# A change to a kernel

A Trainium2 kernel in raw Bass. Each change is traced through the code before it is run; then its result is given, and at the end why.

## The inputs

From the reference program:

~~~python
D_MODEL = 1024
BATCH = 1
SEQ = 2048
DEPTH = 1
MIX_WIDTH = D_MODEL
GLA_HEADS = 4
GLA_DV = (MIX_WIDTH // 2) // GLA_HEADS
GLA_DK = GLA_DV // 2
GLA_GATE_RANK = 16
GLA_GATE_NORM = 16.0
GLA_CHUNK = 16
RET_HEADS = 4
RET_DK = (MIX_WIDTH // 2) // RET_HEADS
RET_DV = RET_DK
RET_CHUNK = 128
ROPE_BASE = 10000.0
N_EXPERTS = 32
TOP_K = 4
D_EXPERT = D_MODEL
SWIGLU_LIMIT = 7.0
SWIGLU_ALPHA = 1.702
EPS = 1e-6
GLA_QK = GLA_HEADS * GLA_DK
GLA_VW = GLA_HEADS * GLA_DV
RET_QK = RET_HEADS * RET_DK
RET_VW = RET_HEADS * RET_DV
MIX_IN = 2 * GLA_QK + 2 * GLA_VW + GLA_GATE_RANK + 2 * RET_QK + 2 * RET_VW
kernel_name = 'hymba_gla_retnet_moe_adaln'
_drawn_inputs = setup_inputs
def setup_inputs(seed: int = 0) -> dict:
    key = jax.random.key(seed)
    ks = jax.random.split(key, 24)
    f32 = jnp.float32
    L, D, E, F = DEPTH, D_MODEL, N_EXPERTS, D_EXPERT
    nrm = lambda k, shape, fan: jax.random.normal(k, shape, f32) * (fan ** -0.5)
    x = jax.random.normal(ks[0], (BATCH, SEQ, D), f32)
    c = jax.random.normal(ks[1], (BATCH, D), f32)
    positions = (jnp.arange(SEQ, dtype=jnp.int32)[None, :]
                 + jax.random.randint(ks[2], (BATCH, 1), 0, 1024, dtype=jnp.int32))
    return {
        'x': x,
        'c': c,
        'positions': positions,
        'w_ada': nrm(ks[3], (L, D, 6 * D), D),
        'b_ada': 0.02 * jax.random.normal(ks[4], (L, 6 * D), f32),
        'norm1': 1.0 + 0.05 * jax.random.normal(ks[5], (L, D), f32),
        'w_in': nrm(ks[6], (L, D, MIX_IN), D),
        'w_gk2': nrm(ks[7], (L, GLA_GATE_RANK, GLA_QK), GLA_GATE_RANK),
        'b_gk': 0.1 * jax.random.normal(ks[8], (L, GLA_QK), f32),
        'gla_onorm': 1.0 + 0.05 * jax.random.normal(ks[9], (L, GLA_DV), f32),
        'ret_onorm': 1.0 + 0.05 * jax.random.normal(ks[10], (L, RET_DV), f32),
        'w_out': nrm(ks[11], (L, MIX_WIDTH, D), MIX_WIDTH),
        'norm2': 1.0 + 0.05 * jax.random.normal(ks[12], (L, D), f32),
        'w_router': nrm(ks[13], (L, D, E), D),
        'b_router': 0.01 * jax.random.normal(ks[14], (L, E), f32),
        'w_gu': nrm(ks[15], (L, E, D, 2 * F), D),
        'b_gu': 0.02 * jax.random.normal(ks[16], (L, E, 2 * F), f32),
        'w_down': nrm(ks[17], (L, E, F, D), F),
        'b_down': 0.02 * jax.random.normal(ks[18], (L, E, D), f32),
        'norm_f': 1.0 + 0.05 * jax.random.normal(ks[19], (D,), f32),
    }
def setup_inputs(seed=0):
    import zlib
    import numpy as np
    out = dict(_drawn_inputs(seed))
    spreads = {}
    factors = {'b_router': 2.673, 'b_gu': 6.905, 'b_down': 8.0}
    for name, (base, spread) in spreads.items():
        noise = np.random.default_rng([zlib.crc32(name.encode()), seed]).standard_normal(out[name].shape)
        drawn = base * np.exp(spread * noise) if base else spread * noise
        out[name] = __import__('jax').numpy.asarray(drawn.astype(out[name].dtype))
    for name, factor in factors.items():
        out[name] = (out[name] * factor).astype(out[name].dtype)
    return out
~~~

## The kernel

This version passes the check below. Parts that the changes do not touch are left out, as marked.

~~~python
from contextlib import ExitStack
import numpy as np
import concourse.bass as bass
from concourse import mybir
P = 128
F32 = mybir.dt.float32
F32R = mybir.dt.float32r
I32 = mybir.dt.int32
ALU = mybir.AluOpType
ACT = mybir.ActivationFunctionType
AX_X = mybir.AxisListType.X
D = 1024
S = 2048
NT = S // P
KD = D // P
N = 512
EPS = 1e-6
GH, GDK, GDV, RANK = 4, 64, 128, 16
RH, RDK = 4, 128
# ... lines 20 to 27 left out
E = 32
# ... lines 29 to 33 left out
ROWS = S + P
PLACES = E * NT
NG = (S * TOPK - E) // (GT * P) + E
# ... lines 37 to 39 left out
FIELDS = 7
# ... lines 41 to 44 left out
class Kit:
    def __init__(self, nc, ctx, phase):
        self.nc, self.ctx, self.phase, self.signals = nc, ctx, phase, []
    def sb(self, name, shape, dt=F32):
        return self.ctx.enter_context(self.nc.sbuf_tensor(f"{self.phase}_{name}", shape, dt))
    def ps(self, name, shape):
        return self.ctx.enter_context(self.nc.psum_tensor(f"{self.phase}_bank_{name}", shape, F32))
    def sem(self, name):
        self.signals.append(self.nc.alloc_semaphore(f"{self.phase}_{name}"))
        return self.signals[-1]
    def sems(self, names):
        return [self.sem(n) for n in names.split()]
    def clear_sems(self):
        self.nc.clear_and_free_semaphores(self.signals)
        self.nc.all_engine_barrier()
class Steps:
    def __init__(self, eng, sem, per_turn=0):
        self.eng, self.sem, self.per_turn, self.base, self.n = eng, sem, per_turn, 0, 0
    def turn(self, i):
        self.base, self.n = i * self.per_turn, 0
    def __call__(self, ins, wait=True):
        ins.then_inc(self.sem, 1)
        self.n += 1
        if wait:
            self.eng.wait_ge(self.sem, self.base + self.n)
    def check(self):
        assert self.n == self.per_turn, (self.n, self.per_turn)
# ... lines 72 to 83 left out
def is_tile(i, n):
    return isinstance(i, int) and i == n
# ... lines 86 to 94 left out
def expert_piece(A, expert, n):
    c, rows = n // PIECES, slice(n % PIECES * SK, (n % PIECES + 1) * SK)
    w, col = (A["w_gu"], (c % 2) * D + (c // 2) * N) if c < 4 else (A["w_down"], (c - 4) * N)
    return w.rearrange("o e (s p) n -> p (o e) s n", p=P)[:, bass.ds(expert, 1), rows, col:col + N]
def row(ap, n=P):
    return ap.rearrange("o n -> (o n)").partition_broadcast(n)
def constants():
# ... lines 102 to 110 left out
    parts["number"] = p[:, None]
# ... lines 112 to 130 left out
GAMMA_TILE = [float(np.exp(P * np.log(1.0 - 2.0 ** (-5.0 - h)))) for h in range(RH)]
def modulation_programs(nc, k, A, keep):
# ... lines 133 to 138 left out
    rows, ROW = k.sb("rows", [P // 2, 2 * D]), 32
    b, norm1_row = rows[0:1], rows[ROW:ROW + 1, 0:D]
    norm1 = k.sb("norm1", [P, D])
    total = k.sb("w_sum", [P, N])
    squares = k.sb("squares", [P, D], mybir.dt.bfloat16)
# ... lines 144 to 154 left out
    w_in = [[k.sem(f"w_in{n}{half}") for half in range(2)] for n in range(FIRST)]
    w_dram = rows_of(A["w_ada"])
    ones, ident = keep["const"]("ones"), keep["const"]("ident")
    def sync(sp):
# ... lines 159 to 166 left out
        col = w_in_column(0)
        for half, landed in enumerate(keep["raw_first"][0:2]):
            rows = slice(half * HK, (half + 1) * HK)
            sp.dma_start(keep["w_raw"][:, 0, rows], rows_of(A["w_in"])[:, rows, col:col + N]).then_inc(landed, 16)
        col = w_in_column(1)
        sp.dma_start(keep["w_raw"][:, 1], rows_of(A["w_in"])[:, :, col:col + N]).then_inc(keep["raw_first"][2], 16)
    def scalar(act):
        act.dma_start(norm1_row, A["norm1"][0:1, :]).then_inc(row_in, 16)
        act.dma_start(b, A["b_ada"][:, 0:2 * D]).then_inc(b_in, 16)
# ... lines 176 to 190 left out
        nc.scalar.activation(rs[:], ssq[:], ACT.Sqrt, scale=1.0 / D, bias=keep["const"]("eps")).then_inc(root_done, 1)
# ... lines 192 to 241 left out
    def tensor(pe):
# ... lines 243 to 248 left out
        nc.tensor.matmul(turned[:], ones[ROW:ROW + 1, :], norm1_row[:, N:D], start=True, stop=True).then_inc(spread_done, 1)
# ... lines 250 to 262 left out
def projection_programs(nc, k, A, keep):
# ... lines 264 to 271 left out
    at = keep["home"] = {"mod": nc.sbuf_base - 4 * (PIECES * N + 2 * N), "stage": nc.sbuf_base}
    stage = k.sb("stage", [P, 2, N])
    at["cross"] = nc.sbuf_base
    cross = k.sb("cross", [P, N])
    squares = cross[:].bitcast(mybir.dt.bfloat16)
    glr_stage, glr_out = k.sb("glr_stage", [2 * RANK, N]), k.sem("glr_out")
# ... lines 278 to 281 left out
    if gap:
        k.sb("apart", [P, gap // 4])
    at["w_hi"] = nc.sbuf_base
    whi, wlo = (k.sb(n, [P, 2, KD, N], F32R) for n in ("w_hi", "w_lo"))
    at["w_lo"], at["end"] = at["w_hi"] + 8 * KD * N, nc.sbuf_base
# ... lines 287 to 289 left out
    sum_done = k.sem("sum_done")
    x_half, root_done, mod_over = keep["x_half"], keep["root_done"], keep["mod_over"]
    t_half = k.sem("t_half")
# ... lines 293 to 295 left out
    turns = cross[:].rearrange("p (t d) -> p t d", t=HT)
# ... lines 297 to 299 left out
    zero_set = k.sem("zero_set")
    TWO_PI = 2 * np.pi
    c1 = float(np.float32(np.floor(TWO_PI * 2 ** 5) / 2 ** 5))
    c2 = float(np.float32(np.floor((TWO_PI - c1) * 2 ** 14) / 2 ** 14))
    c3 = float(np.float32(TWO_PI - c1 - c2))
    MAGIC = 12582912.0
    most = float(np.float32(3.1415925))
    piece_in = [k.sem(f"piece_in{s}") for s in range(PIECES)]
# ... lines 308 to 319 left out
    out_done = [k.sem(f"out_done{s}") for s in range(2)]
# ... lines 321 to 332 left out
    def gpsimd(pool):
# ... lines 334 to 337 left out
        def load_w(half, c):
            g = half * NC_IN + c
            pool.wait_ge(wlo_done, (g - 1) * QUARTERS)
            col = w_in_column(c)
            pool.dma_start(raw[:, g % 2], w_t[:, :, col:col + N]).then_inc(raw_in[g % 2], 16)
# ... lines 343 to 363 left out
        for half in range(2):
# ... lines 365 to 371 left out
            if half == 0:
# ... lines 373 to 376 left out
                pool.dma_start(keep["h2"][S:ROWS, :].rearrange("r (a n) -> r a n", n=P),
                               zeros.to_broadcast([P, D // P, P])).then_inc(keep["zero_out"], 16)
                for y in keep["y"]:
                    pool.dma_start(y[S:ROWS, :].rearrange("r (a n) -> r a n", n=P),
                                   zeros.to_broadcast([P, N // P, P])).then_inc(keep["zero_out"], 16)
# ... lines 382 to 388 left out
    def scalar(act):
# ... lines 390 to 402 left out
        def square(half, i):
# ... lines 404 to 408 left out
            nc.scalar.activation(rs[:, i % 2:i % 2 + 1], ssq[:, i % 2:i % 2 + 1], ACT.Sqrt, scale=1.0 / D,
# ... lines 410 to 488 left out
    def vector(dve):
# ... lines 490 to 517 left out
        def angles(n):
# ... lines 519 to 521 left out
            if n == 1:
                dve.wait_ge(pos_turned, 1)
                angle(nc.vector.tensor_copy(pos[:], mod_ps[:, 0:NT]))
                angle(nc.vector.tensor_tensor(red[:], pos[:].unsqueeze(2).to_broadcast([P, NT, HALF]),
                                              inv_freq[:].unsqueeze(1).to_broadcast([P, NT, HALF]), ALU.mult))
# ... lines 527 to 534 left out
            if n in (4, 5):
                angle(nc.vector.tensor_scalar(wr, r, float(np.pi / 2), None, ALU.add))
                angle(nc.vector.tensor_scalar(turns, wr, float(np.pi), -TWO_PI, ALU.is_gt, ALU.mult))
# ... lines 538 to 550 left out
        for half in range(2):
# ... lines 552 to 577 left out
            def rotate(c, i):
                st = stage[:, i % 2].rearrange("p (h a d) -> p h a d", h=RH, a=2)
                x1x2 = cross[:].rearrange("p (h a d) -> p h a d", h=RH, a=2)
                at = bass.ds(half * HT + i, 1)
                sin, cos = (keep[n][:, at].to_broadcast([P, RH, RDK // 2]) for n in ("sin", "cos"))
# ... lines 583 to 592 left out
            def center(c, i):
# ... lines 594 to 598 left out
                nc.vector.tensor_tensor(st, st, total.unsqueeze(2).to_broadcast([P, RH, RDK]),
# ... lines 600 to 625 left out
            mm = nc.tensor.transpose(tp[:, 0, s], x[:, 0, s * P:(s + 1) * P], keep["const"]("ident"))
# ... lines 627 to 642 left out
                mm = nc.tensor.transpose(tp[:, i % 2, s], x[:, i % 2, s * P:(s + 1) * P], keep["const"]("ident"))
# ... lines 644 to 674 left out
                        nc.tensor.transpose(mod_ps[:, 0:NT], pos_row, keep["const"]("ident")[0:NT, 0:NT]
                                            ).then_inc(pos_turned, 1)
# ... lines 677 to 679 left out
                        nc.tensor.matmul(mod_ps[:], keep["const"]("ones"), mod_sum[:], start=True,
                                         stop=True).then_inc(mod_full, 1)
# ... lines 682 to 691 left out
def entry_programs(nc, k, A, keep):
    keep["root_done"], keep["mod_over"], keep["pos_in"] = k.sems("root_done mod_over pos_in")
    keep["raw_first"], keep["x_first"] = k.sems("raw_first0 raw_first1 raw_first2"), k.sems("x_first0 x_first1")
    keep["x_half"] = [[k.sem(f"x_half{i}{half}") for half in range(2)] for i in range(2)]
    with ExitStack() as ctx:
        km = Kit(nc, ctx, "mod")
        modulation = modulation_programs(nc, km, A, keep)
        keep["small_bytes"] = 4 * (4 * P + KD // 2 * P + 2 * D + D + N + D // 2)
    k.signals += km.signals
    sync, gpsimd, scalar, vector, tensor, tensor_counts = projection_programs(nc, k, A, keep)
    return modulation, (sync, scalar, vector, tensor), gpsimd, tensor_counts
def mixer_programs(nc, k, A, keep):
# ... lines 704 to 709 left out
    MOST_EXP = float(np.exp(80.0))
    GV, GG, RK, RV, RG = (n * N for n in range(5))
    home = keep["home"]
    def up_to(name, where):
        room = home[where] - nc.sbuf_base
        assert room >= 0 and room % 4 == 0, (name, room)
        if room:
            k.sb(name, [P, room // 4])
# ... lines 718 to 726 left out
    up_to("behind_stage", "cross")
    early = k.sb("early", [P, 2, 3 * N])
    glr_t, glr = k.sb("glr_t", [2 * RANK + 1, S + P]), k.sb("glr", [2 * RANK + 1, P])
    own_const = k.sb("const", [P, sum(w for _, w in CONST_AT.values()) - FROM])
    home["w_hi1"], home["w_lo1"] = home["w_hi"] + 4 * KD * N, home["w_lo"] + 4 * KD * N
    up_to("behind_w_hi0", "w_hi1")
    rqT, rkT = (k.sb(n, [P, 2, RH, P]) for n in ("rqT", "rkT"))
    kup, sg, sr = k.sb("kup", [P, 2, GH * GDK]), k.sb("sg", [P, GH, P]), k.sb("sr", [P, RH, P])
# ... lines 735 to 740 left out
    oc, o_out = k.sb("oc", [P, 2, 8, GDV]), k.sb("o_out", [P, 2, D])
    w_out = keep["raw"]
    w_hi, w_lo = keep["split"][:, 0:2], keep["split"][:, 2:4]
    g1 = w_lo[:, 1, KD - 2:KD].bitcast(F32)
    w_out_in, g1_in, w_gated, w_hi_done, w_lo_done = k.sems("w_out_in g1_in w_gated w_hi_done w_lo_done")
    was = keep["from_projection"]
    w_next_in, w_rest_in = k.sems("w_next_in w_rest_in")
    early_first = [k.sem(f"early_first{s}") for s in range(2)]
    def early_landed(eng, u, j):
        if isinstance(j, int) and j == 0:
            eng.wait_ge(early_first[u], 32)
        else:
            eng.wait_ge(early_in[u], j * 32)
    chunk_over = keep["tiles_over"](keep["chunks"] - 1)
    all_over = keep["tiles_over"](keep["chunks"])
    b_run, b_gT, b_q, b_k, b_gs, b_sc, b_go, b_ro = (k.ps(n, [P, N]) for n in "run gT q k gs sc go ro".split())
    b_z, b_gu, b_ru = b_run, b_gs, b_sc
    names = ("glr z az az_e ln la run bs d exps gT qk rt rqT kup gs sg rs sr go ro gu ru gS rR og sqg orr red lnv r8 out").split()
    ev = {n: k.sem("ev_" + n) for n in names}
    glr_in, glr_set, setup_dma, pool_set, wait_carrier = k.sems("glr_in glr_set setup_dma pool_set wait_carrier")
# ... lines 761 to 767 stand in the diff
        at, width = CONST_AT[name]
        return keep["const"](name) if at < CONST_SHARED else own_const[:, at - FROM:at - FROM + width]
    def heads(ap, n):
        return ap.rearrange("p (h d) -> p h d", h=n)
    def has(i, ahead):
        return not (isinstance(i, int) and i + ahead >= NT)
    def sync(sp):
        for u in range(2):
            sp.sem_inc(o_done[u], 16)
        def load_early(t, u):
            for n in ("rt", "gT", "kup"):
                sp.wait_ge(ev[n], t + 1)
            sp.sem_inc(wait_carrier, 1)
            sp.dma_start(early[:, u, 0:N], proj_t[:, bass.ds(t, 1), 0:N]).then_inc(early_in[u], 16)
            sp.dma_start(early[:, u, N:3 * N], proj_t[:, bass.ds(t, 1), C_RQ:C_RQ + 2 * N]).then_inc(early_in[u], 16)
        def load_values(t, u):
            for n in ("gu", "ru"):
                sp.wait_ge(ev[n], t + 1)
            sp.sem_inc(wait_carrier, 1)
            sp.dma_start(late[:, u, GV:GV + N], proj_t[:, bass.ds(t, 1), C_GV:C_GV + N]).then_inc(values_in[u], 16)
            sp.dma_start(late[:, u, RK:RK + 2 * N], proj_t[:, bass.ds(t, 1), C_RK:C_RK + 2 * N]).then_inc(values_in[u], 16)
        def load_gates(t, u):
            sp.wait_ge(ev["out"], t + 1)
            sp.sem_inc(wait_carrier, 1)
            sp.dma_start(late[:, u, GG:GG + N], proj_t[:, bass.ds(t, 1), C_GG:C_GG + N]).then_inc(gates_in[u], 16)
            sp.dma_start(late[:, u, RG:RG + N], proj_t[:, bass.ds(t, 1), C_RG:C_RG + N]).then_inc(gates_in[u], 16)
        def store(t, u):
            sp.wait_ge(ev["out"], t + 3)
            sp.sem_inc(wait_carrier, 1)
            sp.dma_start(o_t[:, bass.ds(t + 1, 1)], o_out[:, u]).then_inc(o_done[u], 16)
        sp.wait_ge(was["mm_done"], all_over)
        load_values(0, 0)
        load_gates(0, 0)
        sp.dma_start(g1, keep["mods"][:, 0].rearrange("p (c n) -> p c n", c=2)).then_inc(g1_in, 16)
        for s, n in ((0, "gla_onorm"), (1, "ret_onorm")):
            sp.dma_start(o_norm[:, s:s + 1], A[n].rearrange("o d -> d o"),
                         allow_slow_non_contiguous=True).then_inc(w_out_in, 16)
        def load_w_out(c, first, last, landed):
            for n in range(2):
# ... lines 807 to 813 stand in the diff
                load_early(i + 2, u)
            if not is_tile(i, 0):
                store(i - 1, 1 - u)
            if has(i, 1):
                load_gates(i + 1, 1 - u)
            if is_tile(i, 0):
                load_w_out(0, 1, GH, w_next_in)
            if is_tile(i, 1):
                load_w_out(1, 0, GH, w_rest_in)
        for s in range(2):
# ... lines 824 to 831 stand in the diff
        pool.sem_inc(w_rest_in, 1)
        pool.wait_ge(was["mm_done"], chunk_over)
        pool.wait_ge(was["post_done"], keep["posts"])
        pool.wait_ge(was["glr_out"], 5 * 16)
        pool.dma_start(glr_t[0:2 * RANK, 0:S], keep["glr"]).then_inc(glr_in, 16)
        for part in range(2):
            pool.dma_start(wgk[part * RANK:(part + 1) * RANK, :],
                           A["w_gk2"].rearrange("o r n -> (o r) n")).then_inc(setup_dma, 16)
        pool.dma_start(wgk[2 * RANK:2 * RANK + 1, :], A["b_gk"]).then_inc(setup_dma, 16)
        pool.dma_start(own_const[:], A["const"][:, FROM:]).then_inc(setup_dma, 16)
        for u in range(2):
            pool.wait_ge(was["out_done"][u], (NC_IN * NT // 4 + 1) * 16)
        for u in range(2):
            pool.dma_start(early[:, u, 0:N], proj_t[:, u:u + 1, 0:N]).then_inc(early_first[u], 16)
            pool.dma_start(early[:, u, N:3 * N], proj_t[:, u:u + 1, C_RQ:C_RQ + 2 * N]).then_inc(early_first[u], 16)
        nc.gpsimd.memset(qt[:], 0.0).then_inc(pool_set, 1)
        def low_rank(t):
            pool.wait_ge(ev["z"], t + 2)
            nc.gpsimd.tensor_copy(glr[:], glr_t[:, bass.ds(t * P, P)]).then_inc(ev["glr"], 1)
        def k_up(t, u, j):
# ... lines 852 to 854 left out
            nc.gpsimd.tensor_tensor(kup[:, u], early[:, u, C_GK:C_GK + GH * GDK], eb[:, u, 2 * P:4 * P],
                                    ALU.mult).then_inc(ev["kup"], 1)
# ... lines 857 to 880 left out
    def scalar_ahead(act):
# ... lines 882 to 894 left out
        def exps(t, u):
# ... lines 896 to 899 left out
            act.wait_ge(ev["kup"], t + 1)
# ... lines 901 to 903 left out
        def turned(t, u):
            act.wait_ge(ev["rt"], t + 3)
# ... lines 906 to 931 left out
        def step(i, u, j):
            if has(i, 1):
                exps(i + 1, 1 - u)
            if not is_tile(i, 0):
# ... lines 936 to 970 left out
    def vector(dve):
        dve.wait_ge(was["mm_done"], chunk_over)
        nc.vector.memset(glr_t[2 * RANK:, :], 1.0).then_inc(glr_set, 1)
        nc.vector.memset(glr_t[0:2 * RANK, S:], 0.0).then_inc(glr_set, 1)
# ... lines 975 to 981 left out
        def differences(t):
# ... lines 983 to 986 left out
            nc.vector.tensor_tensor(dq[:], sub, sub[:, :, SUB // 2 - 1:SUB // 2].to_broadcast([P, 2 * NSUB, SUB]),
                                    ALU.subtract)
            bp = b2.rearrange("p (a t) -> p a t", a=PAIR)
            for c in range(NSUB):
                ref = c * SUB + SUB // 2 - 1
                ins = nc.vector.tensor_tensor(dk[:, :, kfrom[c]:kfrom[c] + kcols[c]], bp[:, :, 0:kcols[c]],
                                              bp[:, :, ref:ref + 1].to_broadcast([P, PAIR, kcols[c]]), ALU.subtract)
            ins.then_inc(ev["d"], 1)
        def decayed(t, u):
            dve.wait_ge(ev["exps"], t + 3)
            dve.wait_ge(ev["gT"], t + 3)
# ... lines 998 to 1014 left out
        def output(t, u, j):
            dve.wait_ge(ev["r8"], t + 3)
            dve.wait_ge(gates_in[u], (j + 1) * 32)
            dve.wait_ge(o_done[u], (j + 1) * 16)
# ... lines 1019 to 1024 left out
        def step(i, u, j):
# ... lines 1026 to 1028 left out
            for c in range(NSUB):
                cols = slice(c * SUB, (c + 1) * SUB)
                ins = nc.vector.tensor_tensor(
                    sg[0:kcols[c], :, cols], heads(b_gs[:], GH)[0:kcols[c], :, cols],
                    const("causal_scaled")[0:kcols[c], cols].unsqueeze(1).to_broadcast([kcols[c], GH, SUB]), ALU.mult)
# ... lines 1034 to 1041 left out
            if not is_tile(i, 0):
# ... lines 1043 to 1063 left out
            if not is_tile(i, 0):
# ... lines 1065 to 1082 left out
    def tensor_ahead(pe):
# ... lines 1084 to 1095 left out
        def gla_turn(t, u, j):
            early_landed(pe, u, j)
            pe.wait_ge(ev["qk"], t + 2)
            for c in range(4):
                mm = nc.tensor.transpose(b_gT[:, c * P:(c + 1) * P], early[:, u, c * P:(c + 1) * P], ident)
            mm.then_inc(ev["gT"], 1)
        def ret_turn(t, u):
            pe.wait_ge(ev["rqT"], t + 2)
            for h in range(RH):
                nc.tensor.transpose(b_q[:, h * P:(h + 1) * P], early[:, u, N + h * P:N + (h + 1) * P], ident)
            for h in range(RH):
                mm = nc.tensor.transpose(b_k[:, h * P:(h + 1) * P], early[:, u, 2 * N + h * P:2 * N + (h + 1) * P], ident)
            mm.then_inc(ev["rt"], 1)
        def step(i, u, j):
# ... lines 1110 to 1147 left out
            pe.wait_ge(ev["kup"], now)
            for c in range(PAIR):
                mm = nc.tensor.matmul(b_gu[:, c * 2 * GDV:(c + 1) * 2 * GDV], kup[:, u, c * P:(c + 1) * P],
# ... lines 1151 to 1186 left out
            mixer[1](pool)
        @block.scalar
        def _(act):
            keep["mixer_act"], rest = mixer[2](act)
            modulation[1](act)
            projection[1](act)
            rest(act)
        @block.vector
        def _(dve):
            modulation[2](dve)
            projection[2](dve)
            mixer[3](dve)
        @block.tensor
        def _(pe):
            keep["mixer_pe"], rest = mixer[4](pe)
            pe_counts(pe)
            modulation[3](pe)
            projection[3](pe)
            rest(pe)
# ... lines 1206 to 1217 stand in the diff
    w_hi, w_lo = keep["split"][:, 0:2], keep["split"][:, 2:4]
    raw, first = pieces_of(keep["raw"]), keep["first"]
    wr = k.sb("w_router", [P, KD, E])
# ... lines 1221 to 1227 stand in the diff
    norm2, bd, g2 = h2, yi[0:3 * E, 1], x2[0:3 * E, 1]
    empty = yi[:, 0].bitcast(I32).rearrange("p (q c) -> p q c", c=2)
    squares = over[:].rearrange("p e t -> p (e t)").bitcast(mybir.dt.bfloat16)
    h2T = k.sb("h2T", [P, KD, P])
    ssq, lnv, rs = (k.sb(n, [P, 1]) for n in ("ssq", "lnv", "rs"))
    lg, lr, ex, W, key, kf, rkf = (k.sb(n, [P, E]) for n in "lg lr ex W key kf rkf".split())
    mask = k.sb("mask", [P, E], F32R)
    before_r, ones_r = (first[:, 1, 0, part * P:(part + 1) * P] for part in range(2))
    best, top = k.sb("best", [P, 8]), k.sb("top", [P, 8])
    neg, den = k.sb("neg", [P, 1]), k.sb("den", [P, 1])
    ri, ra, rb = (k.sb(n, [P, E], I32) for n in ("ri", "ra", "rb"))
    wj, idx, rec = k.sb("wj", [P, TOPK]), k.sb("idx", [P, 2, TOPK], I32), k.sb("rec", [P, 2, TOPK, 2], I32)
    W3, wT = k.sb("W_split", [P, 3, E], F32R), k.sb("wT", [3 * E, P], F32R)
    sm, wt = k.ps("sm", [P, N]), k.ps("wt", [P, N])
    keep["fields"] = wt[0:1, 0:FIELDS * (NG + 2)]
    acc, tp, tq = k.ps("acc", [P, 2, N]), k.ps("tp", [P, KD, P]), k.ps("tq", [P, KD, P])
    names = ("x2a rkr t1 ohi olo mma mm x2 sq lnv rs h2 t2 h2t lg lgs ex W mask rk wt wtc bd yi rec stored").split()
    ev = {n: k.sem("ev_" + n) for n in names}
    setup_dma, pool_set, dve_step, h2_out, place_out, empty_set, empty_out = k.sems(
        "setup_dma pool_set dve_step h2_out place_out empty_set empty_out")
    y_out = [k.sem(f"y_out{s}") for s in range(2)]
    rows_left, table_step = keep["rows_left"], keep["table_step"]
    rank_const = k.sem("rank_const")
# ... lines 1251 to 1257 stand in the diff
    h2_t = keep["h2"].rearrange("(t p) n -> p t n", p=P)
    y_t = [y.rearrange("(t p) n -> p t n", p=P) for y in keep["y"]]
    NOWHERE = 3.0e38
    def sync(sp):
        def load_o(i, u):
            sp.wait_ge(ev["t1"], i + 1)
            sp.dma_start(o[:, u], o_t[:, bass.ds(i + 1, 1)]).then_inc(o_in[u], 16)
        def load_x(i, u):
# ... lines 1266 to 1272 stand in the diff
            sp.dma_start(bd[part * E:(part + 1) * E, :], A["b_down"].rearrange("o e d -> (o e) d")).then_inc(setup_dma, 16)
        for j, t in ((1, sh2[:]), (2, A2[:]), (3, g2)):
            sp.dma_start(t, keep["mods"][0:t.shape[0], j]).then_inc(setup_dma, 16)
        sp.dma_start(norm2[:], row(A["norm2"])).then_inc(setup_dma, 16)
        for u in range(2):
            load_x(u, u)
        def store_y(t, u):
            sp.wait_ge(ev["yi"], t + 3)
            sp.sem_inc(wait_carrier, 1)
            for half in range(2):
                sp.dma_start(y_t[half][:, bass.ds(t, 1)], yi[:, u, half * N:(half + 1) * N]).then_inc(y_out[u], 16)
        for u in range(2):
            sp.sem_inc(y_out[u], 32)
            load_o(2 + u, u)
            load_x(2 + u, u)
        with sp.Fori(2, NT // 2) as j:
            for u in range(2):
                load_o(j * 2 + u, u)
                load_x(j * 2 + u, u)
                store_y(j * 2 + u - 4, u)
        for n in range(RAW):
            sp.dma_start(raw[:, n], expert_piece(A, 0, n)).then_inc(first_in, 16)
        for t in range(NT - 4, NT):
            store_y(t, t % 2)
        for u in range(2):
            sp.wait_ge(y_out[u], 32 * (NT // 2 + 1))
        sp.sem_inc(rows_left, 1)
    def gpsimd(pool):
        nc.gpsimd.memset(run[:], 0.0).then_inc(pool_set, 1)
        for n in names:
            pool.sem_inc(ev[n], 2)
        pool.wait_ge(empty_set, 1)
        pool.dma_start(keep["places"].rearrange("(p q) c -> p (q c)", p=P), yi[:, 0].bitcast(I32)
                       ).then_inc(empty_out, 16)
# ... lines 1307 to 1319 left out
    def scalar(act):
# ... lines 1321 to 1334 left out
        def step(i, u, j):
# ... lines 1336 to 1339 left out
            nc.scalar.activation(lnv[:], ssq[:], ACT.Ln, scale=1.0 / D, bias=const("eps")).then_inc(ev["lnv"], 1)
# ... lines 1341 to 1345 left out
            if is_tile(i, NT - 1):
# ... lines 1347 to 1351 left out
            act.wait_ge(ev["lg"], last)
            for b in range(2):
                ins = nc.scalar.copy(h2T[:, 4 * b:4 * b + 4], tq[:, 4 * b:4 * b + 4])
            ins.then_inc(ev["h2t"], 1)
            if is_tile(i, NT - 1):
                for n in range(2, PIECES):
                    first_weights_hi(n)
            act.wait_ge(ev["lgs"], now)
            act.wait_ge(ev["W"], last)
            nc.scalar.activation(ex[:], lg[:], ACT.Exp, bias=neg[:]).then_inc(ev["ex"], 1)
            weights_t(i)
        split_hi(0, 0)
        split_hi(1, 1)
        for part, name in ((before_r, "before"), (ones_r, "ones")):
            nc.scalar.copy(part, const(name)).then_inc(rank_const, 1)
        act.wait_ge(bd_gated, 1)
        nc.scalar.copy(bd3[:], bd).then_inc(bd_hi, 1)
        for_tiles(act, step)
        act.wait_ge(h2_out, 16 * (NT + 1))
# ... lines 1371 to 1380 stand in the diff
            own(nc.vector.scalar_tensor_tensor(out=A2[:], in0=A2[:], scalar=1.0, in1=norm2[:], op0=ALU.add, op1=ALU.mult))
            dve.wait_ge(pool_set, 1)
            dve.wait_ge(bd_hi, 1)
            lo = slice(E, 2 * E)
            nc.vector.tensor_tensor(bd3[lo], bd[lo], bd3[lo], ALU.subtract).then_inc(bd_lo, 1)
        def first_weights_lo(n, done=first_lo):
            dve.wait_ge(first_hi, n + 1)
            rows = slice(n * SK, (n + 1) * SK)
            nc.vector.tensor_tensor(first[:, 1, rows], raw[:, n], first[:, 0, rows], ALU.subtract).then_inc(done, 1)
        def split_lo(t, u):
            for b in range(2):
                dve.wait_ge(ev["ohi"], t * 2 + b + 3)
                nc.vector.tensor_tensor(olo[:, u, 4 * b:4 * b + 4], tp[:, 4 * b:4 * b + 4], ohi[:, u, 4 * b:4 * b + 4],
                                        ALU.subtract).then_inc(ev["olo"], 1)
        def residual(t, u, j, c):
            dve.wait_ge(ev["mm" if c else "mma"], t + 3)
            dve.wait_ge(x_in[u], (j + 1) * 16)
            cols = slice(c * N, (c + 1) * N)
            nc.vector.tensor_tensor(x2[:, u, cols], acc[:, c], x[:, u, cols], ALU.add).then_inc(ev["x2" if c else "x2a"], 1)
# ... lines 1400 to 1405 left out
        def list_places(t, u):
            dve.wait_ge(ev["rk"], t + 3)
            own(nc.vector.tensor_tensor(rkf[:], sm[:, E:2 * E], run[:], ALU.add))
            own(nc.vector.tensor_tensor(run[:], sm[:, 2 * E:3 * E], run[:], ALU.add))
            dve.sem_inc(ev["rkr"], 1)
            own(nc.vector.tensor_copy(ri[:], rkf[:]))
            own(nc.vector.tensor_scalar(ra[:], ri[:], P - 1, 9, ALU.bitwise_and, ALU.logical_shift_left))
            own(nc.vector.tensor_scalar(rb[:], ri[:], 7, None, ALU.logical_shift_right))
            own(nc.vector.tensor_tensor(kf[:], ra[:], rb[:], ALU.add))
            own(nc.vector.scalar_tensor_tensor(out=kf[:], in0=kf[:], scalar=1.0, in1=const("expert_row"),
                                               op0=ALU.add, op1=ALU.add))
            own(nc.vector.tensor_tensor(key[:], kf[:], mask[:], ALU.mult))
            dve.sem_inc(wait_carrier, 1)
            own(nc.vector.max(top[:], key[:]))
            dve.wait_ge(ev["stored"], t + 1)
            own(nc.vector.tensor_scalar(idx[:, u], top[:, 0:TOPK], 1.0, None, ALU.subtract))
            for c in range(TOPK):
                own(nc.vector.scalar_tensor_tensor(out=pick[:], in0=key[:], scalar=top[:, c:c + 1], in1=W[:],
                                                   op0=ALU.is_equal, op1=ALU.mult, accum_out=wj[:, c:c + 1]))
            own(nc.vector.tensor_copy(rec[:, u, :, 0], const("token")[:, bass.ds(t, 1)].to_broadcast([P, TOPK])))
            nc.vector.tensor_copy(rec[:].bitcast(F32)[:, u, :, 1], wj[:]).then_inc(ev["rec"], 1)
        def step(i, u, j):
            now, last = i + 3, i + 2
            own.base, own.n = SETUP + (0 if is_tile(i, 0) else i * PER - BEFORE), 0
            residual(i, u, j, 1)
            if not is_tile(i, 0):
# ... lines 1432 to 1435 left out
            own(nc.vector.scalar_tensor_tensor(out=h2[:], in0=x2[:, u], scalar=rs[:], in1=A2[:], op0=ALU.mult,
# ... lines 1437 to 1440 left out
            if not is_tile(i, NT - 1):
                residual(i + 1, 1 - u, j + u, 0)
            if not is_tile(i, 0):
                list_places(i - 1, 1 - u)
            dve.wait_ge(ev["lg"], now)
            own(nc.vector.tensor_tensor(lg[:], sm[:, 0:E], br[:], ALU.add))
            dve.sem_inc(wait_carrier, 1)
            own(nc.vector.max(best[:], lg[:]))
            nc.vector.tensor_scalar(neg[:], best[:, 0:1], -1.0, None, ALU.mult).then_inc(ev["lgs"], 1)
            own(nc.vector.memset(best[:, TOPK:8], NOWHERE))
            dve.sem_inc(wait_carrier, 1)
            own(nc.vector.match_replace(lr[:], best[:], lg[:], -NOWHERE))
            nc.vector.tensor_tensor(mask[:], lr[:], lg[:], ALU.not_equal).then_inc(ev["mask"], 1)
            dve.wait_ge(ev["mask"], now)
            dve.wait_ge(ev["ex"], now)
            dve.wait_ge(ev["wt"], last)
            own(nc.vector.tensor_tensor(W[:], ex[:], mask[:], ALU.mult))
            own(nc.vector.tensor_reduce(den[:], W[:], AX_X, ALU.add))
            own(nc.vector.reciprocal(den[:], den[:]))
            own(nc.vector.tensor_scalar(W[:], W[:], den[:], None, ALU.mult))
            own(nc.vector.tensor_copy(W3[:, 0:2], W[:].unsqueeze(1).to_broadcast([P, 2, E])))
            nc.vector.tensor_tensor(W3[:, 2], W[:], W3[:, 0], ALU.subtract).then_inc(ev["W"], 1)
# ... lines 1463 to 1468 stand in the diff
        own.base, own.n = SETUP + NT * PER - BEFORE, 0
        list_places(NT - 1, 1)
        first_rows(NT - 1, 1, NT // 2 - 1)
        dve.sem_inc(rows_left, 1)
        fin = Steps(dve, k.sem("fin"))
        fin(nc.vector.tensor_tensor(run[:], run[:], const("least"), ALU.max))
        for i, above in enumerate((P - 1, HR - 1)):
            fin(nc.vector.tensor_scalar(counts[:, i], run[:], float(above), None, ALU.add))
        fin(nc.vector.tensor_scalar(counts[:], counts[:], 7, None, ALU.logical_shift_right))
        fin(nc.vector.tensor_copy(tiles[:], counts[:, 0]))
        fin(nc.vector.tensor_copy(full, counts[:, 1]))
        fin(nc.vector.scalar_tensor_tensor(out=full, in0=tiles[:], scalar=1.0, in1=full, op0=ALU.min, op1=ALU.max))
        fin(nc.vector.tensor_scalar(gi[:], full, 171.0, 342.0, ALU.mult, ALU.add))
        fin(nc.vector.tensor_scalar(gi[:], gi[:], 9, None, ALU.logical_shift_right))
        fin(nc.vector.tensor_copy(groups[:], gi[:]))
        fin(nc.vector.tensor_tensor(halves, tiles[:], full, ALU.subtract))
        dve.sem_inc(table_ready, 1)
        first_weights_lo(0)
        dve.wait_ge(table_t, 1)
        fin(nc.vector.tensor_copy(turnedT[:].rearrange("e a p -> e (a p)"), wt[0:E, 0:3 * P]))
# ... lines 1489 to 1491 left out
        fin(nc.vector.tensor_copy(per[:, 0:3].rearrange("p a e -> p (a e)"), sm[:, 0:3 * E]))
        fin(nc.vector.tensor_copy(table[:, 4:5], cumg[:, E - 1:E]))
        fin(nc.vector.tensor_tensor(table[:, 5:6], cumt[:, E - 1:E], tiles[:, E - 1:E], ALU.add))
        number, expert = const("number"), col[:, 1:2]
        fin(nc.vector.tensor_scalar(sel[:], cumg, number, None, ALU.is_le))
# ... lines 1497 to 1499 left out
        fin(nc.vector.tensor_tensor(picked[:], per[:], sel[:].unsqueeze(1).to_broadcast([P, 5, E]), ALU.mult))
        fin(nc.vector.tensor_reduce(table[:, picked_at:picked_at + 5], picked[:], AX_X, ALU.add))
        of_cumt, of_cumg, of_full, of_half = (table[:, picked_at + i:picked_at + i + 1] for i in range(1, 5))
        fin(nc.vector.tensor_tensor(col[:, 5:6], number, of_cumg, ALU.subtract))
        fin(nc.vector.tensor_scalar(col[:, 5:6], col[:, 5:6], float(GT), None, ALU.mult))
        fin(nc.vector.tensor_tensor(col[:, 6:7], of_full, col[:, 5:6], ALU.subtract))
        fin(nc.vector.tensor_scalar(table[:, 1:2], col[:, 6:7], float(GT), 0.0, ALU.min, ALU.max))
        one = sel[:, 0:1]
        fin(nc.vector.tensor_scalar(one, col[:, 6:7], 1.0, None, ALU.is_equal))
        fin(nc.vector.scalar_tensor_tensor(out=one, in0=col[:, 5:6], scalar=0.0, in1=one, op0=ALU.is_gt, op1=ALU.mult))
        fin(nc.vector.scalar_tensor_tensor(out=table[:, 1:2], in0=col[:, 6:7], scalar=GT + 1.0, in1=table[:, 1:2],
                                           op0=ALU.is_equal, op1=ALU.subtract))
        fin(nc.vector.tensor_tensor(table[:, 1:2], one, table[:, 1:2], ALU.subtract))
        fin(nc.vector.tensor_tensor(col[:, 5:6], col[:, 5:6], one, ALU.subtract))
        fin(nc.vector.tensor_tensor(col[:, 6:7], col[:, 6:7], one, ALU.add))
        fin(nc.vector.tensor_scalar(col[:, 7:8], table[:, 1:2], 0.0, None, ALU.is_gt))
        fin(nc.vector.tensor_tensor(table[:, 0:1], expert, col[:, 7:8], ALU.mult))
        fin(nc.vector.tensor_tensor(col[:, 4:5], of_cumt, col[:, 5:6], ALU.add))
        fin(nc.vector.tensor_tensor(table[:, 2:3], col[:, 4:5], col[:, 7:8], ALU.mult))
        fin(nc.vector.scalar_tensor_tensor(out=half[:, 1:2], in0=col[:, 6:7], scalar=table[:, 1:2], in1=of_half,
                                           op0=ALU.is_equal, op1=ALU.mult))
        fin(nc.vector.scalar_tensor_tensor(out=table[:, 1:2], in0=half[:, 1:2], scalar=float(HALF_BIT),
                                           in1=table[:, 1:2], op0=ALU.mult, op1=ALU.add))
        fin(nc.vector.scalar_tensor_tensor(out=col[:, 6:7], in0=expert, scalar=float(NT), in1=col[:, 5:6],
                                           op0=ALU.mult, op1=ALU.add))
        nc.vector.tensor_tensor(table[:, 3:4], col[:, 6:7], col[:, 7:8], ALU.mult).then_inc(table_step, 1)
# ... lines 1526 to 1529 left out
    def tensor(pe):
        ident = const("ident")
        def transposed(t, u, j):
            pe.wait_ge(o_in[u], (j + 1) * 16)
# ... lines 1534 to 1547 left out
        def step(i, u, j):
            now, last = i + 3, i + 2
            more = not is_tile(i, NT - 1)
# ... lines 1551 to 1586 left out
            if is_tile(i, NT - 1):
# ... lines 1588 to 1602 left out
        nc.tensor.matmul(sm[:, 0:E], turnedT[:, 2], const("before")[0:E, 0:E], start=True, stop=True)
        nc.tensor.matmul(sm[:, E:2 * E], turnedT[:, 1], const("before")[0:E, 0:E], start=True, stop=True)
        nc.tensor.matmul(sm[:, 2 * E:3 * E], turnedT[:, 0], const("causal")[0:E], start=True, stop=True).then_inc(table_t, 1)
# ... lines 1606 to 1611 left out
def expert_programs(nc, k, A, keep):
    const = keep["const"]
# ... lines 1614 to 1617 left out
    bias = k.sb("bias", [P, 2 * D])
    g2 = k.sb("g2", [P, D])
    xs = k.sb("rows", [P, SLOTS, D])
# ... lines 1621 to 1625 left out
    rec = k.sb("rec", [P, PLACES + GT, 2], I32)
# ... lines 1627 to 1641 left out
    mm_piece = [k.sem(f"mm_piece{j}") for j in range(PIECES - 1)] + [mm_done]
    raw_in = [k.sem(f"raw_in{s}") for s in range(RAW)]
# ... lines 1644 to 1651 left out
    def column(c):
        return (c % 2) * D + (c // 2) * N
# ... lines 1654 to 1656 left out
    EXPERT, TILES, BEFORE, PLACE, COUNT, TOTAL, HALVES = range(FIELDS)
# ... lines 1658 to 1666 left out
    def place_in(w, after=0):
        return ((w >> 14) + after).with_bounds(min_val=0, max_val=PLACES - 1)
# ... lines 1669 to 1737 left out
    def gpsimd(pool):
# ... lines 1739 to 1750 left out
        nc.gpsimd.memset(rec[:, PLACES:], S).then_inc(pad_set, 1)
# ... lines 1752 to 1771 left out
        for half in range(2):
            pool.dma_start(keep["y"][half][S:S + 1, 0:NG + 1].bitcast(I32), word[:]).then_inc(y_out[half], 16)
# ... lines 1774 to 1815 left out
    def scalar(act):
# ... lines 1817 to 1836 left out
        act.dma_start(rec[:, GT:PLACES], listed[:, GT:PLACES]).then_inc(rest_in, 16)
# ... lines 1838 to 1904 left out
    def vector(dve):
        dve.wait_ge(rows_left, LEFT)
        dve.wait_ge(keep["table_t"], 3)
        own = Steps(dve, word_step)
        own(nc.vector.tensor_copy(table[:].rearrange("o (g f) -> o f g", f=FIELDS),
# ... lines 1910 to 1912 left out
        own(nc.vector.scalar_tensor_tensor(out=made, in0=fields[:, 1:NG + 2, TILES:TILES + 1], scalar=8.0,
                                           in1=one[:, :, TILES:TILES + 1], op0=ALU.mult, op1=ALU.add))
        own(nc.vector.scalar_tensor_tensor(out=made, in0=one[:, :, BEFORE:BEFORE + 1], scalar=64.0, in1=made,
# ... lines 1916 to 1965 left out
        def up_times_gate(G, q, t):
            c, u = 2 * q + 1, t % 2
            if t == HALF:
# ... lines 1969 to 1976 left out
                nc.vector.scalar_tensor_tensor(out=act_row[0:HR, t], in0=act_row[0:HR, t], scalar=float(MOST_GATE),
# ... lines 1978 to 1990 left out
            nc.vector.scalar_tensor_tensor(out=act_row[:, t], in0=act_row[:, t], scalar=float(MOST_GATE),
# ... lines 1992 to 2234 left out
def finish_programs(nc, k, A, keep):
    const, y_out, y_rows = keep["const"], keep["y_out"], keep["y_rows_added"]
    xs, bias, act_row, gu, g2 = keep["expert_homes"]
    homes = [keep["raw"][:, i // 4, 2 * (i % 4):2 * (i % 4) + 2].rearrange("p s n -> p (s n)") for i in range(8)]
    homes += [xs[:, t] for t in range(SLOTS)] + [bias[:, j * D:(j + 1) * D] for j in range(2)]
# ... lines 2240 to 2244 left out
    y_in = [k.sem(f"y_in{i}") for i in range(NT)]
# ... lines 2246 to 2266 left out
    def scalar(act):
# ... lines 2268 to 2272 left out
        for i in range(NT):
            act.wait_ge(y_in[i], 32)
            nc.scalar.activation(squares, y[i], ACT.Square, accum_out=ssq[:, i:i + 1]).then_inc(sq_done, 1)
            act.wait_ge(sq_done, i + 1)
            nc.scalar.activation(rms[:, i:i + 1], ssq[:, i:i + 1], ACT.Sqrt, scale=1.0 / D,
                                 bias=const("eps")).then_inc(rms_done, 1)
            if i >= BEHIND:
                store(i - BEHIND)
        for i in range(NT - BEHIND, NT):
            store(i)
        act.wait_ge(out_done, NT * 16)
    def vector(dve):
        dve.wait_ge(nf_in, 16)
        for i in range(NT):
            dve.wait_ge(rms_done, i + 1)
            nc.vector.reciprocal(rinv[:, i:i + 1], rms[:, i:i + 1]).then_inc(inv_done, 1)
            dve.wait_ge(inv_done, i + 1)
            nc.vector.scalar_tensor_tensor(out=y[i], in0=y[i], scalar=rinv[:, i:i + 1], in1=nf,
                                           op0=ALU.mult, op1=ALU.mult).then_inc(done, 1)
    return sync, scalar, vector
def phase_tokens(nc, k, A, keep):
    keep["rows_left"], keep["table_step"] = k.sems("rows_left table_step")
# ... lines 2295 to 2301 stand in the diff
        @block.sync
        def _(sp):
            route[0](sp)
            expert[0](sp)
            finish[0](sp)
        @block.gpsimd
        def _(pool):
            route[1](pool)
            expert[1](pool)
        @block.scalar
        def _(act):
            route[2](act)
            expert[2](act)
            finish[1](act)
        @block.vector
        def _(dve):
            route[3](dve)
            expert[3](dve)
            finish[2](dve)
        @block.tensor
        def _(pe):
            route[4](pe)
            expert[4](pe)
def program(nc, A, out):
    def dram(name, shape, dt=F32):
        return nc.dram_tensor(name, shape, dt, kind="Internal").ap()
    with ExitStack() as ctx:
        k = Kit(nc, ctx, "keep")
        keep = {"mods": dram("mods", (P, 4, D))}
        keep["proj"] = dram("proj", (S, PROJ))
        keep["o"] = dram("mixed", (S + P, D))
        keep["h2"] = dram("h2_rows", (ROWS, D))
        keep["y"] = [dram(f"y_rows{half}", (ROWS, N)) for half in range(2)]
        keep["places"] = dram("places", (P * PLACES, 2), I32)
# ... lines 2336 to 2341 stand in the diff
                phase(nc, k, A, keep)
                k.clear_sems()
        keep["glr"] = dram("low_rank", (2 * RANK, S))
        with ExitStack() as mixing:
            with ExitStack() as early:
                ke = Kit(nc, early, "early")
                keep["A1"], keep["sh1"] = ke.sb("A1", [P, D]), ke.sb("sh1", [P, D])
                keep["silu"] = ke.sb("silu", [P, KD])
                keep["xi_zeta"] = ke.sb("xi_zeta", [P, 2 * RH])
                keep["sin"], keep["cos"] = (ke.sb(n, [P, NT, RDK // 2]) for n in ("sin", "cos"))
                keep["x"], keep["w_raw"] = ke.sb("x", [P, 2, D]), ke.sb("w_raw", [P, 2, KD, N])
                keep["zero"], keep["zero_out"] = ke.sb("zero", [P, P]), ke.sem("zero_out")
                keep["ssq"], keep["rs"] = ke.sb("ssq", [P, 2]), ke.sb("rms", [P, 2])
                keep["x_in"] = [ke.sem(f"x_in{s}") for s in range(2)]
                keep["raw_in"] = [ke.sem(f"raw_in{s}") for s in range(2)]
                keep["rinv"] = ke.sb("rinv", [P, 2])
                keep["pos_i"], keep["inv_freq"] = keep["zero"][0:NT].bitcast(I32), ke.sb("inv_freq", [P, RDK // 2])
                with ExitStack() as c:
                    kp = Kit(nc, c, "ent")
                    modulation, projection, pool_first, pe_counts = entry_programs(nc, kp, A, keep)
# ... lines 2362 to 2364 left out
            with ExitStack() as c:
# ... lines 2366 to 2368 left out
                km.signals += kp.signals + ke.signals
# ... lines 2370 to 2374 left out
def kernel(**inputs):
# ... lines 2376 to 2380 left out
    A = {n: nc.dram_tensor("in_" + n, a.shape, mybir.dt.from_np(a.dtype), kind="ExternalInput").ap()
         for n, a in arrays.items()}
    out = nc.dram_tensor("out", (1, S, D), F32, kind="ExternalOutput").ap()
# ... lines 2384 to 2386 left out
~~~

## The check

Each version is built for the chip and then run in the instruction-level simulator with its race detector on. The run must end, and the outputs must be finite and agree with the reference within bounds. A version can fail by a data race, a semaphore race, a deadlock, NaN or inf, wrong values, a read of memory that it has not written, or a refusal by the build. The simulator fills memory that was never written with NaN and refuses most reads of bytes that still belong to an earlier tile.

## Change 1, to the kernel above

~~~diff
--- before.py
+++ after.py
@@ -761,7 +761,7 @@
     early_in = [k.sem(f"early_in{s}") for s in range(2)]
     values_in = [k.sem(f"values_in{s}") for s in range(2)]
     gates_in = [k.sem(f"gates_in{s}") for s in range(2)]
-    o_done = [k.sem(f"o_done{s}") for s in range(2)]
+    o_done, o_in = keep["o_done"], keep["o_in"]
     proj_t = keep["proj"].rearrange("(t p) n -> p t n", p=P)
     o_t = keep["o"].rearrange("(t p) n -> p t n", p=P)
     def const(name):
@@ -807,7 +807,16 @@
                 sp.dma_start(w_out[:, n, c * GH + first:c * GH + last],
                              rows_of(A["w_out"])[:, n * GH + first:n * GH + last, c * N:(c + 1) * N]).then_inc(landed, 16)
         load_w_out(0, 0, 1, w_out_in)
+        def first_routed_rows():
+            for n in ("rt", "gT", "kup"):
+                sp.wait_ge(ev[n], NT + 2)
+            home_of_o = early[:].rearrange("p u n -> p (u n)")
+            for u in range(2):
+                sp.wait_ge(o_done[u], 2 * 16)
+                sp.dma_start(home_of_o[:, u * D:(u + 1) * D], o_t[:, u + 1:u + 2]).then_inc(o_in[u], 16)
         def step(i, u, j):
+            if is_tile(i, NT - 1):
+                first_routed_rows()
             if has(i, 1):
                 load_values(i + 1, 1 - u)
             if has(i, 2):
@@ -824,8 +833,6 @@
             sp.wait_ge(was["out_done"][s], (NC_IN * NT // 2 + 1) * 16)
         for_tiles(sp, step)
         store(NT - 1, 1)
-        for u in range(2):
-            sp.wait_ge(o_done[u], 16 * (NT // 2 + 1))
     def gpsimd(pool):
         for n in names:
             pool.sem_inc(ev[n], 2)
@@ -1206,12 +1213,17 @@
 def routing_programs(nc, k, A, keep):
     const = keep["const"]
     over = k.sb("over", [P, E, NT])
+    turnedT = k.sb("counts_turned", [E, 3, P])
+    per, picked = k.sb("per_expert", [P, 5, E]), k.sb("picked", [P, 5, E])
+    room = keep["home"]["cross"] - nc.sbuf_base
+    assert room >= 0, room
+    if room:
+        k.sb("apart", [P, room // 4])
+    o = k.sb("o", [P, 2, D])
     run, pick = k.sb("run", [P, E]), k.sb("pick", [P, E])
     tiles, groups, sel = (k.sb(n, [P, E]) for n in "tiles groups sel".split())
     counts, gi = k.sb("counts", [P, 2, E], I32), k.sb("group_counts", [P, E], I32)
-    per, picked = k.sb("per_expert", [P, 5, E]), k.sb("picked", [P, 5, E])
     cumh, cumt, cumg, full, halves = (per[:, i] for i in range(5))
-    turnedT = k.sb("counts_turned", [E, 3, P])
     col, half = k.sb("col", [P, 8]), k.sb("half", [P, 2])
     table = k.sb("table", [P, FIELDS + 4])
     picked_at = FIELDS - 1
@@ -1221,7 +1233,7 @@
     br = k.sb("b_router", [P, E])
     bd3 = k.sb("b_down_split", [3 * E, D], F32R)
     sh2, A2 = (k.sb(n, [P, D]) for n in ("sh2", "A2"))
-    o, x = k.sb("o", [P, 2, D]), k.sb("x", [P, 2, D])
+    x = k.sb("x", [P, 2, D])
     ohi, olo = (k.sb(n, [P, 2, KD, P], F32R) for n in ("o_hi", "o_lo"))
     x2 = k.sb("x2", [P, 2, D])
     h2, yi = k.sb("h2", [P, D]), k.sb("yi", [P, 2, D])
@@ -1251,7 +1263,7 @@
     first_in, first_hi, first_lo, bd_gated, bd_hi, bd_lo = k.sems("first_in first_hi first_lo bd_gated bd_hi bd_lo")
     wait_carrier, table_ready, table_t = k.sems("wait_carrier table_ready table_t")
     keep["table_t"] = table_t
-    o_in = [k.sem(f"o_in{s}") for s in range(2)]
+    o_in, o_done = keep["o_in"], keep["o_done"]
     x_in = [k.sem(f"x_in{s}") for s in range(2)]
     o_t = keep["o"].rearrange("(t p) n -> p t n", p=P)
     x_t = A["x"].rearrange("o (t p) d -> p (o t) d", p=P)
@@ -1266,7 +1278,7 @@
             sp.wait_ge(ev["x2"], i + 1)
             sp.dma_start(x[:, u], x_t[:, bass.ds(i, 1)]).then_inc(x_in[u], 16)
         for u in range(2):
-            load_o(u, u)
+            sp.wait_ge(o_done[u], 16 * (NT // 2 + 1))
         sp.dma_start(wr[:], A["w_router"].rearrange("o (s p) e -> p (o s) e", p=P)).then_inc(setup_dma, 16)
         sp.dma_start(br[:], row(A["b_router"])).then_inc(setup_dma, 16)
         for part in range(3):
@@ -1371,10 +1383,7 @@
         act.sem_inc(rows_left, 1)
     def vector(dve):
         own = Steps(dve, dve_step)
-        own(nc.vector.memset(empty, 0))
-        own(nc.vector.tensor_scalar(col[:, 0:1], const("number"), float(S), None, ALU.add))
-        nc.vector.tensor_copy(empty[:, :, 0], col[:, 0:1].to_broadcast([P, PLACES])).then_inc(empty_set, 1)
-        SETUP, BEFORE, PER = own.n + 1, 15, 25
+        SETUP, BEFORE, PER = 3, 15, 25
         def setup():
             dve.wait_ge(setup_dma, 9 * 16)
             nc.vector.tensor_tensor(bd, bd, g2, ALU.mult).then_inc(bd_gated, 1)
@@ -1463,6 +1472,11 @@
             assert own.n == PER - (BEFORE if is_tile(i, 0) else 0), own.n
         split_lo(0, 0)
         split_lo(1, 1)
+        for u in range(2):
+            dve.wait_ge(o_done[u], 16 * (NT // 2 + 1))
+        own(nc.vector.memset(empty, 0))
+        own(nc.vector.tensor_scalar(col[:, 0:1], const("number"), float(S), None, ALU.add))
+        nc.vector.tensor_copy(empty[:, :, 0], col[:, 0:1].to_broadcast([P, PLACES])).then_inc(empty_set, 1)
         setup()
         residual(0, 0, 0, 0)
         for_tiles(dve, step)
@@ -2295,7 +2309,7 @@
     with ExitStack() as ctx:
         kr = Kit(nc, ctx, "rou")
         route = routing_programs(nc, kr, A, keep)
-    k.signals += kr.signals
+    k.signals += kr.signals + keep["o_in"] + keep["o_done"]
     expert = expert_programs(nc, k, A, keep)
     finish = finish_programs(nc, k, A, keep)
     with nc.Block() as block:
@@ -2336,6 +2350,8 @@
         keep["const_all"] = k.sb("const", [P, CONST_SHARED])
         keep["const"] = lambda name: keep["const_all"][:, CONST_AT[name][0]:sum(CONST_AT[name])]
         keep["out"] = out
+        for name in ("o_in", "o_done"):
+            keep[name] = [nc.alloc_semaphore(f"{name}{s}") for s in range(2)]
         def run(phase):
             with ExitStack() as c:
                 k = Kit(nc, c, phase.__name__[6:9])
~~~

### Trace

1. The hunks in order.
 - Mixer semaphores: `o_done` is no longer a local pair. `o_done, o_in` come from `keep`.
 - Mixer `sync`: `first_routed_rows` runs at the top of step `NT - 1`. It waits on `ev` "rt", "gT" and "kup" and on `o_done`, reads `o_t` tiles 1 and 2, writes `early`, and increments `o_in`.
 - Mixer `sync` end: the wait for the last stores is removed.
 - Routing allocation: `turnedT`, `per` and `picked` move up, a pad runs to `home["cross"]`, and `o` sits there. `x` stands alone.
 - Routing semaphores: `o_in` and `o_done` from `keep`.
 - Routing `sync`: two `load_o` calls become waits on `o_done`.
 - Routing `vector`: the `empty` fill moves behind `split_lo`, after `o_done` waits. `SETUP` is the literal 3.
 - `phase_tokens`: the four semaphores join `k.signals`. `program`: they are allocated once.

2. Do the bytes match? The mixer has `up_to("behind_stage", "cross")`, then `early = k.sb("early", [P, 2, 3 * N])`, so `early` starts at `home["cross"]` and spans 12288 bytes per partition. Flattened, `home_of_o[:, u * D:(u + 1) * D]` covers bytes 0-4095 and 4096-8191. Routing pads to the same address and places `o` [P, 2, D] there, 8192 bytes. `o[:, 0]` and `o[:, 1]` fall exactly on those ranges, and the row width is D on both sides. The bytes are written under the name `early` and read under `o`. The values are in place by address.

3. Are all readers of `early` finished before the overwrite? The readers printed are `gla_turn` (`early[:, u, c * P:...]`, then "gT"), `ret_turn` (columns N to 3N, then "rt") and `k_up` (then "kup"). `load_early(t, u)` guards the same buffer with the same three, at `t + 1`. Each `ev` starts at 2, and tile t raises it to t+3: `turned` waits "rt" at `t + 3`, `decayed` waits "gT" at `t + 3`, PE waits "kup" at `now`. For t = 15 the value is 18, and `NT + 2` is 18. Both slots have been read to the end. The older loads into `early` are ordered too, since `early_landed` precedes the readers.

4. Does that wait close a cycle? At step 15 sync has already issued `load_values(15)` and `load_gates(15)` in step 14 and `load_early(15)` in step 13. Still unissued are `store(14)` and `store(15)`. `output(15)` waits `o_done[1]` for (7+1)*16 = 128, which is 16 plus the stores of tiles 1, 3, ..., 13, and `store(13)` left in step 14. Nothing printed for tile 15 needs `store(14)`. `has(i, 1)` in the old body needs a Python integer for the last tile, so `is_tile(i, NT - 1)` can fire, though `for_tiles` itself is left out.

5. Are the rows in DRAM? `store(t, u)` writes tile t+1 of `o_t`. The new load reads u+1, which is tile u of the mixer. `o_done[u]` begins at 16, and 32 is reached by the store of tile u. Could parts of two stores sum to 32? The Trainium skill's DMA page warns that intermediate counts of two transfers sharing a semaphore can mislead. Here `output(2)` waits `o_done[0]` for 32 before `store(2)` can pass its "out" wait, so stores on one semaphore never overlap. The wait is sound, even though the value may already be near 128 by step 15.

6. Count of `o_in`. The mixer's DMA gives 16. `transposed` waits (j+1)*16, so 16 at j = 0. `load_o(2 + u, u)` gives 32, behind `ev["t1"]`. Unchanged arithmetic. The four semaphores are in no mixer list, so the clear after the mixer spares them, and they are cleared with the token phase.

7. The later rows: `load_o(2, 0)` reads tile 3 of `o_t`. Sync first waits `o_done[u]` for 16*(8+1) = 144, which is 16 plus eight stores. All sixteen tiles have landed by then.

8. The removed wait leaves the last stores reading `o_out` while routing begins. Which routing writes are not behind `o_done`? Every sync DMA is behind it. On vector, `empty`, `setup`, `residual` and all steps are behind it. Pool's places DMA is behind `empty_set`. Those ahead are `run`, `ohi`, `olo`, PSUM, and the scalar copies into `first`, a keep buffer.

9. Can `o_out` lie under `ohi`/`olo`? From `cross`, routing has: `o` to 8192; small tables and `wr`, `br` to about 10.5 thousand; `bd3` to about 14.6; `sh2`, `A2` to 22.8; `x` to 31.0; `ohi`, `olo` to about 47.3; `x2` to 55.5; `h2` to 59.6; `yi` to 67.8. The mixer from `cross` has `early` 12288, `glr_t` 8704, `glr` 512, `own_const`, a pad, `rqT`/`rkT` 8192, `kup`/`sg`/`sr` 6144, then lines left out, then `oc` 8192. That puts `o_out` at 44032 or more before `own_const`, the pad and the left-out lines. A few KiB there clear `olo`. `w_hi1` and `w_lo1` are homes 32 KiB apart; if `oc` and `o_out`, 16384 bytes together, fill the last home, `o_out` falls near `yi` and `h2T`, which agrees with the `empty` fill moved behind `o_done`. Not proved, since those lines are left out; nothing printed shows an overlap.

10. `run` is zeroed by Pool at once, at `cross` + 8192. The new DMAs end at 8192, so they do not meet. The moved `turnedT`, `per`, `picked` lie below `cross`, first written in the final table work.

11. Order on vector. Previously `own` counted 2 before `setup`, giving `SETUP` 3. Now `split_lo` does not use `own`; memset and add count 1 and 2, `setup` counts 3. `residual(0, 0, 0, 0)` does not use it. The first step starts at base 3 as before. `setup` still waits 9*16: `wr`, `br`, three `bd`, three mods, `norm2`.

12. New cycle in routing? `split_lo` needs "ohi", from transposes gated by `o_in`. The "ohi" base of 2 is raised by Pool before its `empty_set` wait. Scalar's `bd_gated` wait comes after both `split_hi`. `o_done` needs only the stores in flight. No loop.

13. Space. The pad asserts `room >= 0`. `cross` is an address whose predecessors are left out, so neither the pad nor the end at `cross` plus about 75 KB can be formed. The mixer places its own buffers between its keep buffers and `cross`, but routing has `first` there too, so the room is not shown.

14. Weighing: no printed line yields a fault. The riskiest access is PE reading `o[:, 0]` from bytes a mixer DMA wrote as `early`; `pe.wait_ge(o_in[u], (j + 1) * 16)` orders it. Remaining risk is the placement of `o_out` against `ohi`/`olo` (a data race), the SBUF total, and the read under a second name. The forecast is a pass.

Verdict before the run: it passes the check (chance of passing: 77 in 100).

### Result

The version passed the check. It also gave the right result on a Trainium2 chip.

## Why change 1 passed

A near version failed with a data race:

~~~text
RaceCondition: Single-core race (core 0)
WRITE(rou_yi) without proper synchronization with prior op READ(mix_o_out) that updates o_done0 to 144, but this WRITE only waited on o_done0 >= 128. Both are SDMA packets (numbered per (queue, engine) ring, over the whole run, in the order their producers registered them): prior is packets on HWDGE queue of SP (qSPDynamicHW) engines 0,1,2,3,4,5,6,7,8,9,10,11,12,13,14,15 (#248 on engine 0); current is packets on HWDGE queue of SP (qSPDynamicHW) engines 0,1,2,3,4,5,6,7,8,9,10,11,12,13,14,15 (#252 on engine 0): the two DMAs spray these bytes over their engines differently (or the simulator does  [cut]
[cut]
~~~

From that version to this one:

~~~diff
--- before.py
+++ after.py
@@ -1278,4 +1278,6 @@
             sp.wait_ge(ev["x2"], i + 1)
             sp.dma_start(x[:, u], x_t[:, bass.ds(i, 1)]).then_inc(x_in[u], 16)
+        for u in range(2):
+            sp.wait_ge(o_done[u], 16 * (NT // 2 + 1))
         sp.dma_start(wr[:], A["w_router"].rearrange("o (s p) e -> p (o s) e", p=P)).then_inc(setup_dma, 16)
         sp.dma_start(br[:], row(A["b_router"])).then_inc(setup_dma, 16)
@@ -1292,6 +1294,4 @@
             for half in range(2):
                 sp.dma_start(y_t[half][:, bass.ds(t, 1)], yi[:, u, half * N:(half + 1) * N]).then_inc(y_out[u], 16)
-        for u in range(2):
-            sp.wait_ge(o_done[u], 16 * (NT // 2 + 1))
         for u in range(2):
             sp.sem_inc(y_out[u], 32)
@@ -1384,8 +1384,5 @@
     def vector(dve):
         own = Steps(dve, dve_step)
-        own(nc.vector.memset(empty, 0))
-        own(nc.vector.tensor_scalar(col[:, 0:1], const("number"), float(S), None, ALU.add))
-        nc.vector.tensor_copy(empty[:, :, 0], col[:, 0:1].to_broadcast([P, PLACES])).then_inc(empty_set, 1)
-        SETUP, BEFORE, PER = own.n + 1, 15, 25
+        SETUP, BEFORE, PER = 3, 15, 25
         def setup():
             dve.wait_ge(setup_dma, 9 * 16)
@@ -1476,4 +1473,9 @@
         split_lo(0, 0)
         split_lo(1, 1)
+        for u in range(2):
+            dve.wait_ge(o_done[u], 16 * (NT // 2 + 1))
+        own(nc.vector.memset(empty, 0))
+        own(nc.vector.tensor_scalar(col[:, 0:1], const("number"), float(S), None, ALU.add))
+        nc.vector.tensor_copy(empty[:, :, 0], col[:, 0:1].to_broadcast([P, PLACES])).then_inc(empty_set, 1)
         setup()
         residual(0, 0, 0, 0)
~~~

The change deletes the mixer's closing waits on `o_done`. The last stores can therefore still be reading `o_out` when routing writes the bytes that replace it.

The near version's report shows that order missing. Its message names WRITE(`rou_yi`) against READ(`mix_o_out`), both packets on SP's HWDGE queue. The only printed SP loads into `yi` are those into `bd`, since `bd = yi[0:3 * E, 1]`, so that pair is likely.

The figures fit the code. `output` for tile 14 waits `o_done[0]` for (7+1)*16 = 128, and `store(14, 0)` raises it to 16+8*16 = 144. Near's `wait_ge(o_done[u], 16 * (NT // 2 + 1))` stood after `store_y`'s definition, behind the `bd` loads, so they were ordered only to 128.

This version puts that wait for 144 before the `wr` load, so every routing DMA on SP follows both semaphores. The vector fill of `empty`, which is `yi[:, 0]`, moves behind the same wait, and the Pool places DMA follows through `empty_set`. The part of the message shown does not say whether the near version's early fill also raced.

The deciding rule is the DMA page's, for two DMAs that spray the shared bytes over their engines differently: a wait for the full completion count, not queue order, orders one after the other. The message agrees, noting that the two spray over engines differently. Before the change, the mixer's own final wait did this work.

The trace in hindsight. The forecast was right. Steps 7 and 8 decided it: the wait for 144 precedes every sync DMA, and the vector work on `yi` follows it too. The recounts agree: 44032 bytes in step 9, 128 in step 4, 18 in step 3, `SETUP` 3 and nine setup DMAs in step 11.

Step 14 ranked the read of `o` as the riskiest access, while the near run points at `yi`. Step 9 guessed, over left-out lines, that `o_out` falls near `yi`; the message confirms an overlap with `yi`. The pass also settles the doubts over `olo`, the SBUF total and the second name for `early`. Steps 4, 9 and 13 rested partly on left-out lines.

To carry over. When a phase's closing wait on its output stores is moved into the next phase, check that it stands before every DMA and engine write into a buffer that takes over the stored-from bytes, and that it asks for the last store's count (here 144, not 128).
